# A change to a kernel

A Trainium2 kernel in Tile. Each change is traced through the code before it is run; then its result is given, and at the end why.

## The inputs

From the reference program:

~~~python
D_MODEL = 1024
BATCH = 1
SEQ = 1024
DEPTH = 1
FOX_HEADS = 8
FOX_HEAD_DIM = 64
FOX_WIDTH = FOX_HEADS * FOX_HEAD_DIM
DIFF_HEADS = 4
DIFF_QK_DIM = 64
DIFF_V_DIM = 2 * DIFF_QK_DIM
DIFF_WIDTH = DIFF_HEADS * DIFF_V_DIM
BRANCH_WIDTH = 512
N_BRANCHES = 2
BLOCK_Q = 128
ROPE_THETA = 10000.0
NORM_EPS = 1e-6
SUBLN_EPS = 1e-5
SPLIT_SIZES = [
    FOX_WIDTH,
    FOX_WIDTH,
    FOX_WIDTH,
    FOX_HEADS,
    FOX_WIDTH,
    DIFF_HEADS * 2 * DIFF_QK_DIM,
    DIFF_HEADS * 2 * DIFF_QK_DIM,
    DIFF_WIDTH,
    DIFF_WIDTH,
    N_BRANCHES * D_MODEL,
]
N_IN = sum(SPLIT_SIZES)
SPLIT_POINTS = [int(v) for v in np.cumsum(SPLIT_SIZES)[:-1]]
kernel_name = "hybrid_fox_diffattn_gated_merge"
_drawn_inputs = setup_inputs
def setup_inputs(seed: int = 0) -> dict:
    key = jax.random.key(seed)
    ks = jax.random.split(key, 13)
    f32 = jnp.float32
    x = jax.random.normal(ks[0], (BATCH, SEQ, D_MODEL), f32)
    g_pre = 1.0 + 0.1 * jax.random.normal(ks[1], (DEPTH, D_MODEL), f32)
    w_in = jax.random.normal(ks[2], (DEPTH, D_MODEL, N_IN), f32) * D_MODEL ** -0.5
    b_forget = jax.random.uniform(ks[3], (DEPTH, FOX_HEADS), f32, minval=1.0, maxval=5.0)
    lambda_q1 = 0.1 * jax.random.normal(ks[4], (DEPTH, DIFF_QK_DIM), f32)
    lambda_k1 = 0.1 * jax.random.normal(ks[5], (DEPTH, DIFF_QK_DIM), f32)
    lambda_q2 = 0.1 * jax.random.normal(ks[6], (DEPTH, DIFF_QK_DIM), f32)
    lambda_k2 = 0.1 * jax.random.normal(ks[7], (DEPTH, DIFF_QK_DIM), f32)
    g_subln = 1.0 + 0.1 * jax.random.normal(ks[8], (DEPTH, DIFF_V_DIM), f32)
    w_branch = jax.random.normal(ks[9], (DEPTH, N_BRANCHES, BRANCH_WIDTH, D_MODEL), f32) * BRANCH_WIDTH ** -0.5
    w_out = jax.random.normal(ks[10], (DEPTH, D_MODEL, D_MODEL), f32) * D_MODEL ** -0.5
    g_post = 1.0 + 0.1 * jax.random.normal(ks[11], (DEPTH, D_MODEL), f32)
    return {"x": x, "g_pre": g_pre, "w_in": w_in, "b_forget": b_forget,
            "lambda_q1": lambda_q1, "lambda_k1": lambda_k1,
            "lambda_q2": lambda_q2, "lambda_k2": lambda_k2,
            "g_subln": g_subln, "w_branch": w_branch, "w_out": w_out,
            "g_post": g_post}
def setup_inputs(seed=0):
    import zlib
    import numpy as np
    out = dict(_drawn_inputs(seed))
    spreads = {}
    factors = {'lambda_k1': 2.696, 'lambda_q2': 2.86}
    for name, (base, spread) in spreads.items():
        noise = np.random.default_rng([zlib.crc32(name.encode()), seed]).standard_normal(out[name].shape)
        drawn = base * np.exp(spread * noise) if base else spread * noise
        out[name] = __import__('jax').numpy.asarray(drawn.astype(out[name].dtype))
    for name, factor in factors.items():
        out[name] = (out[name] * factor).astype(out[name].dtype)
    return out
~~~

## The kernel

This version passes the check below. Parts that the changes do not touch are left out, as marked.

~~~python
import math
from contextlib import ExitStack
import concourse.bass as bass
import concourse.tile as tile
from concourse import mybir
from concourse.masks import make_identity
from concourse._compat import with_exitstack
F32 = mybir.dt.float32
F32R = mybir.dt.float32r
BF16 = mybir.dt.bfloat16
AF = mybir.ActivationFunctionType
ALU = mybir.AluOpType
PSUM = bass.MemoryType.PSUM
DRAM = bass.MemoryType.DRAM
P = 128
S = 1024
D = 1024
KT = D // P
NB = S // P
CH = 512
NEG = -1.0e30
SKEW = 1
YORD = ((), (0,), (1,), (2,), (3,), (4, 5), (6, 7), ())
ZFILL = ((0,), (1,), (2,), (3,), (4,), (), (5,), (6, 7))
BIG = 3.0e38
EPS = 1e-6
SUB_EPS = 1e-5
LAM_INIT = 0.8 - 0.6 * math.exp(-0.3 * 0)
QA, KA_, VA, ZA, QB, KB_, VB, ZB, GT = 0, 512, 1024, 1544, 2056, 2568, 3080, 3592, 4104
def f32(ap):
    return ap.bitcast(F32)
# ... lines 32 to 50 left out
):
    nc = tc.nc
    x2 = x[0]
    w = w_in[0]
    wb = w_branch[0]
    wo = w_out[0]
    out2 = out[0]
    const = ctx.enter_context(tc.tile_pool(name="const", bufs=1))
    small = ctx.enter_context(tc.tile_pool(name="small", bufs=4))
    dram = ctx.enter_context(tc.tile_pool(name="dram", bufs=1, space=DRAM))
    hpool = ctx.enter_context(tc.tile_pool(name="hpool", bufs=1))
    wpool = ctx.enter_context(tc.tile_pool(name="wpool", bufs=2))
    ident = const.tile([P, P], F32, name="ident")
    make_identity(nc, ident)
    identb = const.tile([P, P], BF16, name="identb")
    nc.vector.tensor_copy(identb, ident)
    maskb = const.tile([P, P], BF16, name="maskb")
# ... lines 68 to 72 left out
    mhalf = const.tile([P, 1], F32, name="mhalf")
    nc.gpsimd.memset(mhalf, -0.5)
    bf_bc = const.tile([P, 8], F32, name="bf_bc")
    gsub = const.tile([P, 1], F32, name="gsub")
    nlam = const.tile([P, 1], F32, name="nlam")
    fg = const.tile([P, NB, 8], F32, name="fg")
    hT = [[[hpool.tile([P, 4, CH], F32R, tag=f"h{part}{kh}{sh}", name=f"hT{part}{kh}{sh}")
            for sh in range(2)] for kh in range(2)] for part in range(2)]
    vb_d = dram.tile([S, 4, 256], F32, name="vb_d")
    va_d = dram.tile([S, 4, 256], F32, name="va_d")
    cum_d = dram.tile([8, S], F32, name="cum_d")
    y_d = [dram.tile([P, S], F32, name=f"y_d{t}") for t in range(8)]
    g_d = [[dram.tile([P, S], F32, name=f"g_d{d}_{b}") for b in range(2)] for d in range(KT)]
    z_d = [dram.tile([P, S], F32, name=f"z_d{t}") for t in range(8)]
    def rstd_of(dst, ss, n, eps):
        nc.gpsimd.tensor_scalar(dst, ss, 1.0 / n, eps, op0=ALU.mult, op1=ALU.add)
        nc.gpsimd.tensor_tensor(dst, dst, mhalf, op=ALU.pow)
    bigs = ExitStack()
    big = bigs.enter_context(tc.tile_pool(name="big", bufs=3))
    with ExitStack() as st:
        vw = st.enter_context(tc.tile_pool(name="vw", bufs=1))
        xp = st.enter_context(tc.tile_pool(name="xp", bufs=2))
        tps = st.enter_context(tc.tile_pool(name="tps", bufs=2, space=PSUM))
        pv1 = st.enter_context(tc.tile_pool(name="pv1", bufs=2, space=PSUM))
        g_row = vw.tile([1, D], F32, name="g_row")
        nc.sync.dma_start(g_row, g_pre[0:1])
        one1 = vw.tile([1, P], F32, name="one1")
        nc.gpsimd.memset(one1, 1.0)
        g_bc = vw.tile([P, D], F32, name="g_bc")
        for half in range(2):
            hs = slice(half * CH, (half + 1) * CH)
            tp = tps.tile([P, CH], F32, tag="tp", name=f"gbc{half}")
# ... lines 105 to 108 left out
        def load_wv(k):
            raw = xp.tile([P, 1032], F32, tag="wvraw", name=f"wvraw{k}", bufs=3)
            nc.sync.dma_start(raw[:, 0:512], w[k * P:(k + 1) * P, VB:VB + 512])
            nc.sync.dma_start(raw[:, 512:1032], w[k * P:(k + 1) * P, VA:VA + 520])
            wv_hi[k] = vw.tile([P, 1032], F32R, name=f"wvhi{k}")
            wv_lo[k] = vw.tile([P, 1032], F32R, name=f"wvlo{k}")
            for a, b in ((0, 512), (512, 1032)):
                nc.gpsimd.tensor_scalar(
                    wv_hi[k][:, a:b], raw[:, a:b], 1.0, 1.0, op0=ALU.mult, op1=ALU.mult)
                nc.vector.tensor_tensor(
                    wv_lo[k][:, a:b], raw[:, a:b], wv_hi[k][:, a:b], op=ALU.subtract)
        def x_block(i):
            xs = wpool.tile([P, D], F32, tag="wraw", name=f"xs{i}")
            nc.sync.dma_start(xs, x2[i * P:(i + 1) * P, :])
            xg = xp.tile([P, D], F32, tag="xg", name=f"xg{i}", bufs=2)
            ss = small.tile([P, 1], F32, tag="ss", name=f"ss{i}")
            nc.scalar.activation(xg, xs, AF.Square, accum_out=ss)
            rs = small.tile([P, 1], F32, tag="rs", name=f"rs{i}")
            rstd_of(rs, ss, D, EPS)
            for half in range(2):
# ... lines 129 to 131 left out
                tp = tps.tile([P, CH], F32, tag="tp", name=f"xt{i}_{half}")
# ... lines 133 to 140 left out
        def v_block(i):
# ... lines 142 to 144 left out
            ps = [
                pv1.tile([P, CH], F32, tag=f"v{n}", name=f"pv{i}_{n}")[:, 0:b - a]
# ... lines 147 to 156 left out
            sb = wpool.tile([P, 4, 256], F32R, tag="whi", name=f"vbs{i}")
# ... lines 158 to 161 left out
            sa = wpool.tile([P, 8, 128], F32R, tag="wlo", name=f"vas{i}")
# ... lines 163 to 179 left out
    def load_w(name, src, hi_act=False, lo_pool=False):
        raw = wpool.tile([P, KT, P], F32, tag="wraw", name=f"raw_{name}")
        nc.sync.dma_start(raw, src)
        hi = wpool.tile([P, KT, P], F32R, tag="whi", name=f"hi_{name}")
        lo = wpool.tile([P, KT, P], F32R, tag="wlo", name=f"lo_{name}")
        if hi_act:
            nc.scalar.copy(hi, raw)
        else:
            nc.gpsimd.tensor_scalar(hi, raw, 1.0, 1.0, op0=ALU.mult, op1=ALU.mult)
        eng = nc.gpsimd if lo_pool else nc.vector
        eng.tensor_tensor(lo, raw, hi, op=ALU.subtract)
        return hi, lo
    def w_cols(c0):
        return w[:, c0:c0 + P].rearrange("(k p) n -> p k n", p=P)
    def project(ps, wt, c):
        hi, lo = wt
        for k in range(KT):
            for a, h in ((hi, 0), (hi, 1), (lo, 0)):
                nc.tensor.matmul(
                    ps, lhsT=a[:, k, :], rhs=hT[h][k // 4][c][:, k % 4, :],
                    start=(k == 0 and a is hi and h == 0), stop=(k == KT - 1 and a is lo))
    with ExitStack() as st:
        qk = st.enter_context(tc.tile_pool(name="qk", bufs=2))
        pp = st.enter_context(tc.tile_pool(name="pp", bufs=6))
        ptp = st.enter_context(tc.tile_pool(name="ptp", bufs=3))
        stg = st.enter_context(tc.tile_pool(name="stg", bufs=2))
        pj = st.enter_context(tc.tile_pool(name="pj", bufs=2, space=PSUM))
        sps = st.enter_context(tc.tile_pool(name="sps", bufs=3, space=PSUM))
        tps = st.enter_context(tc.tile_pool(name="tps2", bufs=2, space=PSUM))
        yps = st.enter_context(tc.tile_pool(name="yps", bufs=1, space=PSUM))
        nc.sync.dma_start(gsub, g_subln.rearrange("o p -> p o"))
        nc.gpsimd.tensor_scalar(gsub, gsub, 1.0 - LAM_INIT, 1.0, op0=ALU.mult, op1=ALU.mult)
        cosT = big.tile([P, S], F32, tag="big", name="cosT")
        nc.sync.dma_start(cosT, cos_t)
        sinT = big.tile([P, S], F32, tag="big", name="sinT")
        nc.sync.dma_start(sinT, sin_t)
        dmask = big.tile([P, S], F32, tag="big", name="dmask")
# ... lines 217 to 221 left out
        def unit_proj(u):
# ... lines 223 to 225 left out
            T = {}
            for n in ("TA", "TB", "KA", "KB", "KC"):
                T[n] = qk.tile([P, S], F32R, tag=n, name=f"{n}{u}")
            def rope(ps, c, nm):
                sl = slice(c * CH, (c + 1) * CH)
                raw = stg.tile([P, CH], F32, tag="raw", name=f"raw{nm}", bufs=3)
                nc.scalar.copy(raw, ps)
                sw = stg.tile([P, CH], F32, tag="sw", name=f"sw{nm}")
                for b in range(4):
                    o = b ^ 1
                    nc.sync.dma_start(sw[b * 32:(b + 1) * 32, :], raw[o * 32:(o + 1) * 32, :])
                nc.vector.tensor_tensor(raw, raw, cosT[:, sl], op=ALU.mult)
                nc.gpsimd.tensor_tensor(sw, sw, sinT[:, sl], op=ALU.mult)
                nc.vector.tensor_tensor(raw, raw, sw, op=ALU.add)
                return raw
            def q_chunk(wt, c):
                sl = slice(c * CH, (c + 1) * CH)
                ps = pj.tile([P, CH], F32, tag="pj", name=f"pq{u}_{c}")
                project(ps, wt, c)
                src = rope(ps, c, f"q{u}_{c}") if diff else ps
                TA, TB = T["TA"], T["TB"]
                nc.scalar.copy(TA[0:64, sl], src[0:64])
                nc.vector.tensor_tensor(TA[64:128, sl], src[0:64], TA[0:64, sl], op=ALU.subtract)
                nc.scalar.copy(TB[64:128, sl], src[64:128])
                nc.vector.tensor_tensor(TB[0:64, sl], src[64:128], TB[64:128, sl], op=ALU.subtract)
            def k_chunk(wt, c):
                sl = slice(c * CH, (c + 1) * CH)
                ps = pj.tile([P, CH], F32, tag="pj", name=f"pk{u}_{c}")
                project(ps, wt, c)
                src = rope(ps, c, f"k{u}_{c}") if diff else ps
                A, B, C = T["KA"], T["KB"], T["KC"]
                nc.scalar.copy(A[0:64, sl], src[0:64])
                nc.scalar.copy(B[64:128, sl], src[64:128])
                nc.vector.tensor_tensor(C[0:64, sl], src[0:64], A[0:64, sl], op=ALU.subtract)
                nc.vector.tensor_tensor(C[64:128, sl], src[64:128], B[64:128, sl], op=ALU.subtract)
                nc.sync.dma_start(f32(A[64:128, sl]), f32(A[0:64, sl]))
                nc.sync.dma_start(f32(B[0:64, sl]), f32(B[64:128, sl]))
            box = {}
            def mk(kind, c, c0):
                def run():
                    if kind not in box:
                        box[kind] = load_w(f"{kind}{u}", w_cols(c0))
                    (q_chunk if kind == "q" else k_chunk)(box[kind], c)
                return run
# ... lines 270 to 272 left out
        def z_tasks(t):
            return spill_tasks(f"z{t}", (ZA + t * P) if t < 4 else (ZB + (t - 4) * P), z_d[t])
        def spill_tasks(nm, c0, dst):
            box = {}
            def mk(c):
                def run():
                    if not box:
                        box[0] = load_w(nm, w_cols(c0))
                    ps = pj.tile([P, CH], F32, tag="pj", name=f"p{nm}_{c}")
                    project(ps, box[0], c)
                    zs = stg.tile([P, CH], F32, tag="raw", name=f"s{nm}_{c}", bufs=3)
                    nc.scalar.copy(zs, ps)
                    nc.sync.dma_start(dst[:, c * CH:(c + 1) * CH], zs)
                return run
            return [mk(0), mk(1)]
        def pieces(i):
            n = (i + 1) * P
            if n <= CH:
                return [(0, n)]
            if n == 5 * P:
                return [(0, 3 * P), (3 * P, n)]
            return [(0, CH), (CH, n)]
        def s_row(T, m, i, bias, boff, pe_mask, nm):
            A, B = (T["TA"], T["KA"]) if m == 0 else (T["TB"], T["KB"])
            rows = slice(0, 64) if m == 0 else slice(64, 128)
            C = T["KC"]
            n = (i + 1) * P
            qs = slice(i * P, (i + 1) * P)
            pr = pp.tile([P, S], F32, tag="P", name=f"P{nm}_{m}_{i}")
            mx = small.tile([P, 2], F32, tag="mx", name=f"mx{nm}_{m}_{i}", bufs=8)
            pcs = pieces(i)
            for j, (a, b) in enumerate(pcs):
                ps = sps.tile([P, CH], F32, tag="S", name=f"S{nm}_{m}_{i}_{j}")[:, 0:b - a]
# ... lines 306 to 316 left out
            le = small.tile([P, 1], F32, tag="l", name=f"l{nm}_{m}_{i}", bufs=8)
# ... lines 318 to 321 left out
        def av(rows, g, vt, hoff, fox, evac, nm):
            yp = yps.tile([P, 2 * P], F32, tag="y", name=f"yp{nm}")
            parts = {}
            def trans(jj):
                pt = tps.tile([P, CH], F32, tag="tp", name=f"pt{nm}_{jj}")
                ph = ptp.tile([P, CH], F32R, tag="ph", name=f"ph{nm}_{jj}")
                pl = ptp.tile([P, CH], F32R, tag="pl", name=f"pl{nm}_{jj}")
# ... lines 329 to 364 left out
        def unit_attn(u, T):
            diff = u < 4
            t = u if diff else u - 4
            vt = qk.tile([P, NB, 256], F32R, tag="V", name=f"V{u}")
# ... lines 369 to 371 left out
            def load():
                nc.sync.dma_start(f32(vt), src)
                if not diff:
                    for m in range(2):
                        b = big.tile([P, S], F32, tag="big", name=f"cb{u}_{m}")
                        h = 2 * t + m
                        nc.sync.dma_start(b, cum_d[h:h + 1, :].to_broadcast([P, S]))
                        cb.append(b)
            if diff:
                def row(i, rows):
                    boff = S - (i + 1) * P
                    p1, l1 = s_row(T, 0, i, dmask, boff, False, f"d{u}")
                    p2, l2 = s_row(T, 1, i, dmask, boff, False, f"d{u}")
                    n = (i + 1) * P
                    nc.vector.tensor_tensor(l2, l2, nlam, op=ALU.mult)
                    nc.gpsimd.tensor_scalar(
                        p2[:, 0:n], p2[:, 0:n], l2, 1.0, op0=ALU.mult, op1=ALU.mult)
                    nc.vector.scalar_tensor_tensor(
                        p1[:, 0:n], p1[:, 0:n], l1, p2[:, 0:n], op0=ALU.mult, op1=ALU.add)
                    rows[i] = p1
                def evac(g):
                    def run(yp):
                        ys = stg.tile([P, 2 * P], F32, tag="ys", name=f"ys{u}_{g}")
                        nc.scalar.copy(ys, yp)
                        nc.sync.dma_start(y_d[u][:, g * 2 * P:(g + 1) * 2 * P], ys)
                    return run
# ... lines 398 to 403 left out
            else:
                ysb = {}
                def row(m, i, rows):
                    p1, l1 = s_row(T, m, i, cb[m], 0, True, f"f{u}")
                    n = (i + 1) * P
                    nc.gpsimd.tensor_scalar(
                        p1[:, 0:n], p1[:, 0:n], l1, 1.0, op0=ALU.mult, op1=ALU.mult)
                    rows[i] = p1
                def evac(m, g):
                    def run(yp):
                        if m == 0:
                            ysb[g] = stg.tile([P, 2 * P], F32, tag="ys", name=f"ys{u}_{g}")
                        tmp = stg.tile([P, 2 * P], F32, tag="yt", name=f"yt{u}_{m}_{g}", bufs=1)
                        nc.scalar.copy(tmp[64:128], yp[64:128])
                        nc.vector.tensor_tensor(
                            ysb[g][64 * m:64 * m + 64], yp[0:64], tmp[64:128], op=ALU.add)
                        if m == 1:
                            nc.sync.dma_start(y_d[u][:, g * 2 * P:(g + 1) * 2 * P], ysb[g])
                    return run
# ... lines 423 to 431 left out
        lt = pp.tile([P, 4, 64], F32, tag="P", name="lt")
        for n, v in enumerate((lq1, lk1, lq2, lk2)):
            nc.sync.dma_start(lt[:, n, :], v[0:1].to_broadcast([P, 64]))
        le = small.tile([P, 2], F32, tag="le", name="le", bufs=1)
# ... lines 436 to 443 left out
        def forget_sums():
            fgf = fg.rearrange("p a b -> p (a b)")
            fs = pp.tile([P, 4, 64], F32, tag="P", name="fs")
# ... lines 447 to 459 left out
            lf = pp.tile([8, S], F32, tag="P", name="lf")
            cum = pp.tile([8, S], F32, tag="P", name="cum")
            ones8 = pp.tile([8, S], F32, tag="P", name="ones8")
            nc.gpsimd.memset(ones8, 1.0)
            for half in range(2):
                tp = tps.tile([P, CH], F32, tag="tp", name=f"ft{half}")
# ... lines 466 to 472 left out
        T, tasks = unit_proj(0)
# ... lines 474 to 502 left out
    wx = gw.enter_context(tc.tile_pool(name="wx", bufs=2))
    tmp = gw.enter_context(tc.tile_pool(name="tmp", bufs=8))
    ydp = gw.enter_context(tc.tile_pool(name="ydp", bufs=1))
    xst = ExitStack()
    xps = xst.enter_context(tc.tile_pool(name="xps", bufs=8, space=PSUM))
    onesr = wx.tile([P, P], F32R, tag="onesr", name="onesr", bufs=1)
    nc.gpsimd.tensor_scalar(onesr, ident, 0.0, 1.0, op0=ALU.mult, op1=ALU.add)
    epsb = wx.tile([P, 1], F32, tag="epsb", name="epsb", bufs=1)
    nc.gpsimd.memset(epsb, SUB_EPS)
    def split(dst, src, hi_eng=None):
        hi, lo = dst[:, 0], dst[:, 1]
        nc.scalar.copy(hi, src)
        nc.vector.tensor_tensor(lo, src, hi, op=ALU.subtract)
    opn = [0]
    def a_operands(nm, a11, a12, a21, a22, kt, order):
        res = {}
        s = {}
        def comb(name, x, y, op):
            t = wx.tile([P, kt, P], F32, tag="comb", name=f"{name}_{nm}", bufs=3)
            (nc.gpsimd if kt == 4 else nc.vector).tensor_tensor(t, x, y, op=op)
            return t
        def src(m):
            if m in (5, 6, 3) and "1" not in s:
                s["1"] = comb("S1", a21, a22, ALU.add)
            if m in (6, 3) and "2" not in s:
                s["2"] = comb("S2", s["1"], a11, ALU.subtract)
            if m == 3:
                return comb("S4", a12, s["2"], ALU.subtract)
            if m == 7:
                return comb("S3", a11, a21, ALU.subtract)
            return {1: a11, 2: a12, 4: a22, 5: s.get("1"), 6: s.get("2")}[m]
        for m in order:
            v = src(m)
            pool, tag = ((wpool, "whi"), (wpool, "wlo"), (wx, "wop"))[opn[0] % 3]
            opn[0] += 1
            t = pool.tile([P, 2, kt, P], F32R, tag=tag, name=f"a{m}_{nm}")
            split(t, v)
            res[m] = t
        return res
    def wino(nm, a_ops, b_ops, kt, order, out11, out12, out21, out22):
        x, c = {}, {}
        def new(key):
            c[key] = tmp.tile([P, CH], F32, tag="t", name=f"c{key}_{nm}")
            return c[key]
        def add(dst, a, b):
            nc.vector.tensor_tensor(dst, a, b, op=ALU.add)
        for m in order:
            x[m] = xps.tile([P, CH], F32, tag="x", name=f"x{m}_{nm}")
            a = a_ops[m]
            bh, bl = b_ops[m]
            for k in range(kt):
                for n, (ai, bb) in enumerate(((0, bh), (0, bl), (1, bh))):
                    nc.tensor.matmul(x[m], lhsT=a[:, ai, k, :], rhs=bb[:, k, :],
                                     start=(k == 0 and n == 0), stop=(k == kt - 1 and n == 2))
            if m == 1:
                nc.scalar.copy(new("11"), x[1])
            if "u2" not in c and "11" in c and 6 in x:
                add(new("u2"), x[6], c["11"])
            if "12" not in c and "u2" in c and 5 in x:
                add(new("12"), x[5], c["u2"])
            if "u3" not in c and "12" in c and 7 in x:
                c["u3"] = c["u2"]
                add(c["u3"], x[7], c["u3"])
                add(new("22"), x[5], c["u3"])
                out22(c["22"])
            if 2 in x and "u2" in c and out11:
                add(c["11"], x[2], c["11"])
                out11(c["11"])
                out11 = None
            if 3 in x and "12" in c and out12:
                add(c["12"], x[3], c["12"])
                out12(c["12"])
                out12 = None
            if 4 in x and "22" in c and out21:
                add(c["u3"], x[4], c["u3"])
                out21(c["u3"])
                out21 = None
        assert not (out11 or out12 or out21)
    tst = ExitStack()
    tpool = tst.enter_context(tc.tile_pool(name="tpool", bufs=1))
    yz = {}
    def y_load(t):
        g = t // 2
        if t % 2 == 0:
            if t < 4:
                yz[g] = ydp.tile([P, 2, S], F32, tag=f"yd{g}", name=f"yd{g}")
            else:
                yz[g] = hpool.tile([P, 2, S], F32, tag=f"h{g - 2}01", name=f"yf{g}")
        nc.sync.dma_start(yz[g][:, t % 2, :], y_d[t])
    def y_work(t, c):
        ys = yz[t // 2][:, t % 2, c * CH:(c + 1) * CH]
        zs = tmp.tile([P, CH], F32, tag="t", name=f"zs{t}_{c}")
        nc.sync.dma_start(zs, z_d[(t + 4) % 8][:, c * CH:(c + 1) * CH])
        if t < 4:
            sq = tmp.tile([P, CH], F32, tag="t", name=f"sq{t}_{c}")
            nc.scalar.activation(sq, ys, AF.Square)
            sr = wx.tile([P, 2, CH], F32R, tag="wop", name=f"sr{t}_{c}")
            split(sr, sq)
            ps = xps.tile([P, CH], F32, tag="x", name=f"ssq{t}_{c}")
            for part in range(2):
                nc.tensor.matmul(ps, lhsT=onesr, rhs=sr[:, part], start=(part == 0), stop=(part == 1))
            nc.scalar.activation(sq, ps, AF.Sqrt, bias=epsb, scale=1.0 / P)
            nc.vector.reciprocal(sq, sq)
            nc.vector.scalar_tensor_tensor(ys, ys, gsub, sq, op0=ALU.mult, op1=ALU.mult)
        nc.gpsimd.tensor_tensor(ys, ys, zs, op=ALU.mult)
        nc.scalar.activation(zs, zs, AF.Sigmoid)
        nc.vector.tensor_tensor(ys, ys, zs, op=ALU.mult)
    def gate_out(d, br, c, g, src):
        nc.scalar.activation(g, src, AF.Sigmoid)
        nc.sync.dma_start(g_d[d][br][:, c * CH:(c + 1) * CH], g)
    def gates_plain(d):
        for br in range(2):
            wt = load_w(f"g{br}_{d}", w_cols(GT + br * D + d * P), True, True)
            for c in range(2):
                ps = xps.tile([P, CH], F32, tag="x", name=f"pg{d}_{br}_{c}")
                project(ps, wt, c)
                gate_out(d, br, c, tmp.tile([P, CH], F32, tag="t", name=f"g{d}_{br}_{c}"), ps)
    hB = {1: (0, 0), 2: (1, 0), 3: (1, 1)}
    b_ops = {m: (hT[0][kh][sh], hT[1][kh][sh]) for m, (kh, sh) in hB.items()}
    def h_combinations():
        for m in (5, 6, 7, 4):
            b_ops[m] = tuple(
                tpool.tile([P, 4, CH], F32R, tag=f"T{m}{part}", name=f"T{m}{part}")
                for part in range(2))
        for k in range(4):
            def full(kh, sh):
                t = tmp.tile([P, CH], F32, tag="t", name=f"f{kh}{sh}_{k}")
                nc.gpsimd.tensor_tensor(t, hT[0][kh][sh][:, k, :], hT[1][kh][sh][:, k, :], op=ALU.add)
                return t
            def parts(m, t):
                hi, lo = (b_ops[m][part][:, k, :] for part in range(2))
                nc.scalar.copy(hi, t)
                nc.vector.tensor_tensor(lo, t, hi, op=ALU.subtract)
            f12, f11, f22, f21 = full(0, 1), full(0, 0), full(1, 1), full(1, 0)
            nc.vector.tensor_tensor(f11, f12, f11, op=ALU.subtract)
            parts(5, f11)
            nc.vector.tensor_tensor(f11, f22, f11, op=ALU.subtract)
            parts(6, f11)
            nc.vector.tensor_tensor(f12, f22, f12, op=ALU.subtract)
            parts(7, f12)
            nc.vector.tensor_tensor(f21, f21, f11, op=ALU.subtract)
            parts(4, f21)
    def gates_pair(d, order):
        raw = []
        for br in range(2):
            r = wpool.tile([P, KT, P], F32, tag="wraw", name=f"raw{d}_{br}")
            nc.sync.dma_start(r, w_cols(GT + br * D + d * P))
            raw.append(r)
        a = a_operands(f"g{d}", raw[0][:, 0:4], raw[0][:, 4:8], raw[1][:, 0:4], raw[1][:, 4:8], 4, order)
        wino(f"g{d}", a, b_ops, 4, order,
             *(lambda t, br=br, c=c: gate_out(d, br, c, t, t) for br in range(2) for c in range(2)))
    ORD = (1, 6, 5, 7, 2, 3, 4)
# ... lines 655 to 658 left out
    for d in range(1, KT):
# ... lines 660 to 663 left out
        for t in YORD[d]:
            for c in range(2):
                y_work(t, c)
    tst.close()
    mpool = gw.enter_context(tc.tile_pool(name="mpool", bufs=1))
    mg = mpool.tile([P, KT, S], F32, name="mg")
    eslots = [(mpool, f"e{n}") for n in range(4)]
    hslots = [(hpool, f"h{part}{kh}{sh}") for kh, sh in ((0, 0), (1, 0), (1, 1)) for part in range(2)]
    def y_combinations(br, slots):
        lo, hi = (yz[2], yz[3]) if br == 0 else (yz[0], yz[1])
        b11, b12, b21, b22 = lo[:, :, 0:CH], lo[:, :, CH:S], hi[:, :, 0:CH], hi[:, :, CH:S]
        res = {}
        def parts(m, src):
            pool, tag = slots.pop(0)
            t = pool.tile([P, 2, 2, CH], F32R, tag=tag, name=f"y{m}_{br}")
            split(t, src)
            res[m] = (t[:, 0], t[:, 1])
        parts(1, b11)
        t1 = wx.tile([P, 2, CH], F32, tag="tt", name=f"t1_{br}", bufs=1)
        nc.vector.tensor_tensor(t1, b12, b11, op=ALU.subtract)
        parts(5, t1)
        nc.vector.tensor_tensor(t1, b22, t1, op=ALU.subtract)
        parts(6, t1)
        nc.vector.tensor_tensor(t1, b21, t1, op=ALU.subtract)
        parts(4, t1)
        t3 = wx.tile([P, 2, CH], F32, tag="tt", name=f"t3_{br}", bufs=1)
        nc.vector.tensor_tensor(t3, b22, b12, op=ALU.subtract)
        parts(7, t3)
        parts(2, b21)
        parts(3, b22)
        return res
    def branch_pair(br, p, yb):
        raw = wpool.tile([P, 2, 4, P], F32, tag="wraw", name=f"rawb{br}_{p}")
        for n in range(2):
            d = 2 * p + n
            nc.sync.dma_start(
                raw[:, n], wb[br][:, d * P:(d + 1) * P].rearrange("(k p) n -> p k n", p=P))
        a = a_operands(f"b{br}_{p}", raw[:, 0, 0:2], raw[:, 0, 2:4], raw[:, 1, 0:2], raw[:, 1, 2:4], 2, ORD)
        def out(n, c):
            d = 2 * p + n
            m = mg[:, d, c * CH:(c + 1) * CH]
            def run(t):
                if br == 1:
                    nc.sync.dma_start(m, g_d[d][1][:, c * CH:(c + 1) * CH])
                    nc.gpsimd.tensor_tensor(m, t, m, op=ALU.mult)
                else:
                    g = tmp.tile([P, CH], F32, tag="t", name=f"ga{d}_{c}")
                    nc.sync.dma_start(g, g_d[d][0][:, c * CH:(c + 1) * CH])
                    nc.gpsimd.tensor_tensor(g, t, g, op=ALU.mult)
                    (nc.vector if n == c else nc.gpsimd).tensor_tensor(m, m, g, op=ALU.add)
            return run
        wino(f"b{br}_{p}", a, yb, 2, ORD, out(0, 0), out(0, 1), out(1, 0), out(1, 1))
    ybr = y_combinations(1, eslots + hslots[0:3])
    for p in range(4):
        branch_pair(1, p, ybr)
    yar = y_combinations(0, hslots[3:6] + eslots)
    for p in range(4):
        branch_pair(0, p, yar)
    xst.close()
    with ExitStack() as st:
        ops = st.enter_context(tc.tile_pool(name="ops", bufs=8, space=PSUM))
        gp_bc = wx.tile([P, D], F32, tag="tt", name="gp_bc", bufs=1)
        nc.sync.dma_start(gp_bc, g_post[0:1].to_broadcast([P, D]))
        wslots = [(ydp, "yd0"), (ydp, "yd1"), hslots[0], hslots[1], hslots[2], (hpool, "h001"), (hpool, "h101"), hslots[3]]
        wo_t = {}
        for q in range(4):
            for part in range(2):
                pool, tag = wslots[2 * q + part]
                wo_t[part, q] = pool.tile([P, 2, D], F32R, tag=tag, name=f"wo{part}_{q}")
            for k in (2 * q, 2 * q + 1):
                raw = wpool.tile([P, D], F32, tag="wraw", name=f"wor{k}")
                nc.sync.dma_start(raw, wo[k * P:(k + 1) * P, :])
                hi, lo = wo_t[0, q][:, k % 2], wo_t[1, q][:, k % 2]
                nc.gpsimd.tensor_scalar(hi, raw, 1.0, 1.0, op0=ALU.mult, op1=ALU.mult)
                nc.vector.tensor_tensor(lo, raw, hi, op=ALU.subtract)
        def m_parts(i):
            res = []
            src = mg[:, :, i * P:(i + 1) * P]
            hi = wpool.tile([P, KT, P], F32R, tag="whi", name=f"mh{i}")
            lo = wpool.tile([P, KT, P], F32R, tag="wlo", name=f"ml{i}")
            nc.scalar.copy(hi, src)
            nc.vector.tensor_tensor(lo, src, hi, op=ALU.subtract)
            return hi, lo
        def finish(i, ps):
            sl = slice(i * P, (i + 1) * P)
            ss = small.tile([P, 2], F32, tag="oss", name=f"oss{i}")
            xs, o = [], []
            for e in range(2):
                es = slice(e * CH, (e + 1) * CH)
                xs.append(tmp.tile([P, CH], F32, tag="t", name=f"ox{i}_{e}"))
                nc.sync.dma_start(xs[e], x2[sl, es])
                o.append(tmp.tile([P, CH], F32, tag="t", name=f"oo{i}_{e}"))
                nc.scalar.activation(o[e], ps[e], AF.Square, accum_out=ss[:, e:e + 1])
            rs = small.tile([P, 1], F32, tag="ors", name=f"ors{i}")
            nc.vector.tensor_tensor(rs, ss[:, 0:1], ss[:, 1:2], op=ALU.add)
            rstd_of(rs, rs, D, EPS)
            for e in range(2):
                es = slice(e * CH, (e + 1) * CH)
                nc.vector.scalar_tensor_tensor(
                    o[e], ps[e], rs, gp_bc[:, es], op0=ALU.mult, op1=ALU.mult)
                eng = nc.vector if i == NB - 1 and e == 1 else nc.gpsimd
                eng.tensor_tensor(o[e], o[e], xs[e], op=ALU.add)
                nc.sync.dma_start(out2[sl, es], o[e])
        for grp in ((0, 1), (2, 3), (4, 5), (6,), (7,)):
            ps, mp = {}, {}
            for i in grp:
                mp[i] = m_parts(i)
                for e in range(2):
                    ps[i, e] = ops.tile([P, CH], F32, tag="o", name=f"po{i}_{e}")
            order = [(k, e) for k in range(KT) for e in range(2)]
            if len(grp) == 1:
                order.sort(key=lambda ke: ke[1])
            for k, e in order:
                for i in grp:
                    for a, b in ((0, 0), (0, 1), (1, 0)):
                        nc.tensor.matmul(
                            ps[i, e], lhsT=mp[i][a][:, k, :],
                            rhs=wo_t[b, k // 2][:, k % 2, e * CH:(e + 1) * CH],
                            start=(k == 0 and a == 0 and b == 0), stop=(k == KT - 1 and a == 1))
            for i in grp:
                finish(i, [ps[i, 0], ps[i, 1]])
    gw.close()
_INS = ["x", "g_pre", "w_in", "b_forget", "lambda_q1", "lambda_k1", "lambda_q2", "lambda_k2",
        "g_subln", "w_branch", "w_out", "g_post"]
_OUTS = [((1, 1024, 1024), "float32")]
def _rope_tables():
    import numpy as np
    pos = np.arange(S, dtype=np.float32)
    inv = (10000.0 ** (-np.arange(0, 64, 2, dtype=np.float32) / np.float32(64)).astype(np.float64)).astype(np.float32)
    ang = (pos[:, None] * inv[None, :]).astype(np.float64)
    c = np.cos(ang).astype(np.float32).T
    s = np.sin(ang).astype(np.float32).T
    return np.ascontiguousarray(np.concatenate([c, c, c, c])), np.ascontiguousarray(np.concatenate([-s, s, -s, s]))
def kernel(**inputs):
# ... lines 798 to 804 left out
    for name in _INS:
        a = _np.ascontiguousarray(inputs[name])
        arrays[f"in_{name}_dram"] = a
        args.append(nc.dram_tensor(f"in_{name}_dram", a.shape, _mybir.dt.from_np(a.dtype), kind="ExternalInput").ap())
    for name, a in zip(("cos", "sin"), _rope_tables()):
        arrays[f"in_{name}_dram"] = a
        args.append(nc.dram_tensor(f"in_{name}_dram", a.shape, _mybir.dt.from_np(a.dtype), kind="ExternalInput").ap())
    for i, (shape, dtype) in enumerate(_OUTS):
        dt = _mybir.dt.from_np(_np.dtype(dtype))
        args.append(nc.dram_tensor(f"out_{i}_dram", shape, dt, kind="ExternalOutput").ap())
# ... lines 815 to 819 left out
~~~

## The check

Each version is built for the chip and then run in the instruction-level simulator with its race detector on. The run must end, and the outputs must be finite and agree with the reference within bounds. A version can fail by a data race, a semaphore race, a deadlock, NaN or inf, wrong values, a read of memory that it has not written, or a refusal by the build. The simulator fills memory that was never written with NaN and refuses most reads of bytes that still belong to an earlier tile. Tile gives a tile its slot at its first write; tiles of one tag take their slots in the order in which the code first writes them, while other ready work may be reordered; a deadlock over slots is found when the kernel is built.

## Change 1, to the kernel above

~~~diff
--- before.py
+++ after.py
@@ -20,7 +20,8 @@
 CH = 512
 NEG = -1.0e30
 SKEW = 1
-YORD = ((), (0,), (1,), (2,), (3,), (4, 5), (6, 7), ())
+YORD = ((), ((0, 0),), ((0, 1), (1, 0)), ((1, 1), (2, 0)), ((2, 1), (4, 0), (4, 1)),
+        ((3, 0), (5, 0), (5, 1)), ((3, 1), (6, 0), (6, 1), (7, 0), (7, 1)), ())
 ZFILL = ((0,), (1,), (2,), (3,), (4,), (), (5,), (6, 7))
 BIG = 3.0e38
 EPS = 1e-6
@@ -509,37 +510,33 @@
     nc.gpsimd.tensor_scalar(onesr, ident, 0.0, 1.0, op0=ALU.mult, op1=ALU.add)
     epsb = wx.tile([P, 1], F32, tag="epsb", name="epsb", bufs=1)
     nc.gpsimd.memset(epsb, SUB_EPS)
-    def split(dst, src, hi_eng=None):
+    def split(dst, src, eng=nc.vector):
         hi, lo = dst[:, 0], dst[:, 1]
         nc.scalar.copy(hi, src)
-        nc.vector.tensor_tensor(lo, src, hi, op=ALU.subtract)
+        eng.tensor_tensor(lo, src, hi, op=ALU.subtract)
     opn = [0]
-    def a_operands(nm, a11, a12, a21, a22, kt, order):
-        res = {}
-        s = {}
-        def comb(name, x, y, op):
-            t = wx.tile([P, kt, P], F32, tag="comb", name=f"{name}_{nm}", bufs=3)
-            (nc.gpsimd if kt == 4 else nc.vector).tensor_tensor(t, x, y, op=op)
-            return t
-        def src(m):
-            if m in (5, 6, 3) and "1" not in s:
-                s["1"] = comb("S1", a21, a22, ALU.add)
-            if m in (6, 3) and "2" not in s:
-                s["2"] = comb("S2", s["1"], a11, ALU.subtract)
-            if m == 3:
-                return comb("S4", a12, s["2"], ALU.subtract)
-            if m == 7:
-                return comb("S3", a11, a21, ALU.subtract)
-            return {1: a11, 2: a12, 4: a22, 5: s.get("1"), 6: s.get("2")}[m]
-        for m in order:
-            v = src(m)
+    def left_operands(nm, a11, a12, a21, a22):
+        comb = {}
+        def combine(name, x, y, op):
+            if name not in comb:
+                comb[name] = wx.tile([P, 4, P], F32, tag="comb", name=f"{name}_{nm}", bufs=4)
+                nc.gpsimd.tensor_tensor(comb[name], x, y, op=op)
+            return comb[name]
+        def s1():
+            return combine("S1", a21, a22, ALU.add)
+        def s2():
+            return combine("S2", s1(), a11, ALU.subtract)
+        def get(m):
+            v = {1: lambda: a11, 2: lambda: a12, 4: lambda: a22, 5: s1, 6: s2,
+                 3: lambda: combine("S4", a12, s2(), ALU.subtract),
+                 7: lambda: combine("S3", a11, a21, ALU.subtract)}[m]()
             pool, tag = ((wpool, "whi"), (wpool, "wlo"), (wx, "wop"))[opn[0] % 3]
             opn[0] += 1
-            t = pool.tile([P, 2, kt, P], F32R, tag=tag, name=f"a{m}_{nm}")
-            split(t, v)
-            res[m] = t
-        return res
-    def wino(nm, a_ops, b_ops, kt, order, out11, out12, out21, out22):
+            t = pool.tile([P, 2, 4, P], F32R, tag=tag, name=f"a{m}_{nm}")
+            split(t, v, nc.gpsimd if m in (2, 4) else nc.vector)
+            return t
+        return get
+    def wino(nm, left, right, order, out11, out12, out21, out22):
         x, c = {}, {}
         def new(key):
             c[key] = tmp.tile([P, CH], F32, tag="t", name=f"c{key}_{nm}")
@@ -547,13 +544,12 @@
         def add(dst, a, b):
             nc.vector.tensor_tensor(dst, a, b, op=ALU.add)
         for m in order:
+            a = left(m)
             x[m] = xps.tile([P, CH], F32, tag="x", name=f"x{m}_{nm}")
-            a = a_ops[m]
-            bh, bl = b_ops[m]
-            for k in range(kt):
-                for n, (ai, bb) in enumerate(((0, bh), (0, bl), (1, bh))):
-                    nc.tensor.matmul(x[m], lhsT=a[:, ai, k, :], rhs=bb[:, k, :],
-                                     start=(k == 0 and n == 0), stop=(k == kt - 1 and n == 2))
+            for k in range(4):
+                for n, (ai, bi) in enumerate(((0, 0), (0, 1), (1, 0))):
+                    nc.tensor.matmul(x[m], lhsT=a[:, ai, k, :], rhs=right[m][bi][k],
+                                     start=(k == 0 and n == 0), stop=(k == 3 and n == 2))
             if m == 1:
                 nc.scalar.copy(new("11"), x[1])
             if "u2" not in c and "11" in c and 6 in x:
@@ -577,7 +573,11 @@
                 add(c["u3"], x[4], c["u3"])
                 out21(c["u3"])
                 out21 = None
+            yield
         assert not (out11 or out12 or out21)
+    def run_all(*gens):
+        for _ in zip(*gens):
+            pass
     tst = ExitStack()
     tpool = tst.enter_context(tc.tile_pool(name="tpool", bufs=1))
     yz = {}
@@ -618,19 +618,20 @@
                 project(ps, wt, c)
                 gate_out(d, br, c, tmp.tile([P, CH], F32, tag="t", name=f"g{d}_{br}_{c}"), ps)
     hB = {1: (0, 0), 2: (1, 0), 3: (1, 1)}
-    b_ops = {m: (hT[0][kh][sh], hT[1][kh][sh]) for m, (kh, sh) in hB.items()}
+    h_ops = {m: [[hT[part][kh][sh][:, k, :] for k in range(4)] for part in range(2)]
+             for m, (kh, sh) in hB.items()}
     def h_combinations():
         for m in (5, 6, 7, 4):
-            b_ops[m] = tuple(
-                tpool.tile([P, 4, CH], F32R, tag=f"T{m}{part}", name=f"T{m}{part}")
-                for part in range(2))
+            ts = [tpool.tile([P, 4, CH], F32R, tag=f"T{m}{part}", name=f"T{m}{part}")
+                  for part in range(2)]
+            h_ops[m] = [[t[:, k, :] for k in range(4)] for t in ts]
         for k in range(4):
             def full(kh, sh):
                 t = tmp.tile([P, CH], F32, tag="t", name=f"f{kh}{sh}_{k}")
                 nc.gpsimd.tensor_tensor(t, hT[0][kh][sh][:, k, :], hT[1][kh][sh][:, k, :], op=ALU.add)
                 return t
             def parts(m, t):
-                hi, lo = (b_ops[m][part][:, k, :] for part in range(2))
+                hi, lo = h_ops[m][0][k], h_ops[m][1][k]
                 nc.scalar.copy(hi, t)
                 nc.vector.tensor_tensor(lo, t, hi, op=ALU.subtract)
             f12, f11, f22, f21 = full(0, 1), full(0, 0), full(1, 1), full(1, 0)
@@ -648,9 +649,10 @@
             r = wpool.tile([P, KT, P], F32, tag="wraw", name=f"raw{d}_{br}")
             nc.sync.dma_start(r, w_cols(GT + br * D + d * P))
             raw.append(r)
-        a = a_operands(f"g{d}", raw[0][:, 0:4], raw[0][:, 4:8], raw[1][:, 0:4], raw[1][:, 4:8], 4, order)
-        wino(f"g{d}", a, b_ops, 4, order,
-             *(lambda t, br=br, c=c: gate_out(d, br, c, t, t) for br in range(2) for c in range(2)))
+        left = left_operands(f"g{d}", raw[0][:, 0:4], raw[0][:, 4:8], raw[1][:, 0:4], raw[1][:, 4:8])
+        run_all(wino(f"g{d}", left, h_ops, order,
+                     *(lambda t, br=br, c=c: gate_out(d, br, c, t, t)
+                       for br in range(2) for c in range(2))))
     ORD = (1, 6, 5, 7, 2, 3, 4)
     h_combinations()
     gates_plain(0)
@@ -661,127 +663,124 @@
             for t in range(4, 8):
                 y_load(t)
         gates_pair(d, ORD if d < KT - 1 else (7, 5, 6, 4, 1, 2, 3))
-        for t in YORD[d]:
-            for c in range(2):
-                y_work(t, c)
+        for t, c in YORD[d]:
+            y_work(t, c)
     tst.close()
     mpool = gw.enter_context(tc.tile_pool(name="mpool", bufs=1))
     mg = mpool.tile([P, KT, S], F32, name="mg")
-    eslots = [(mpool, f"e{n}") for n in range(4)]
-    hslots = [(hpool, f"h{part}{kh}{sh}") for kh, sh in ((0, 0), (1, 0), (1, 1)) for part in range(2)]
-    def y_combinations(br, slots):
-        lo, hi = (yz[2], yz[3]) if br == 0 else (yz[0], yz[1])
-        b11, b12, b21, b22 = lo[:, :, 0:CH], lo[:, :, CH:S], hi[:, :, 0:CH], hi[:, :, CH:S]
-        res = {}
-        def parts(m, src):
-            pool, tag = slots.pop(0)
-            t = pool.tile([P, 2, 2, CH], F32R, tag=tag, name=f"y{m}_{br}")
-            split(t, src)
-            res[m] = (t[:, 0], t[:, 1])
-        parts(1, b11)
-        t1 = wx.tile([P, 2, CH], F32, tag="tt", name=f"t1_{br}", bufs=1)
-        nc.vector.tensor_tensor(t1, b12, b11, op=ALU.subtract)
-        parts(5, t1)
-        nc.vector.tensor_tensor(t1, b22, t1, op=ALU.subtract)
-        parts(6, t1)
-        nc.vector.tensor_tensor(t1, b21, t1, op=ALU.subtract)
-        parts(4, t1)
-        t3 = wx.tile([P, 2, CH], F32, tag="tt", name=f"t3_{br}", bufs=1)
-        nc.vector.tensor_tensor(t3, b22, b12, op=ALU.subtract)
-        parts(7, t3)
-        parts(2, b21)
-        parts(3, b22)
-        return res
-    def branch_pair(br, p, yb):
-        raw = wpool.tile([P, 2, 4, P], F32, tag="wraw", name=f"rawb{br}_{p}")
-        for n in range(2):
-            d = 2 * p + n
-            nc.sync.dma_start(
-                raw[:, n], wb[br][:, d * P:(d + 1) * P].rearrange("(k p) n -> p k n", p=P))
-        a = a_operands(f"b{br}_{p}", raw[:, 0, 0:2], raw[:, 0, 2:4], raw[:, 1, 0:2], raw[:, 1, 2:4], 2, ORD)
-        def out(n, c):
-            d = 2 * p + n
-            m = mg[:, d, c * CH:(c + 1) * CH]
+    hslot = {(kh, sh): [(hpool, f"h{part}{kh}{sh}") for part in range(2)]
+             for kh in range(2) for sh in range(2)}
+    eslot = [(mpool, f"e{n}") for n in range(4)]
+    def slot(s, shape, dtype, name):
+        return s[0].tile(shape, dtype, tag=s[1], name=name)
+    yT = {}
+    for g, ss in ((2, eslot[0:2]), (3, eslot[2:4]), (0, hslot[0, 0]), (1, hslot[1, 0])):
+        yT[g] = [slot(ss[part], [P, 2, S], F32R, f"yT{part}_{g}") for part in range(2)]
+        for j in range(2):
+            nc.scalar.copy(yT[g][0][:, j], yz[g][:, j])
+            nc.vector.tensor_tensor(yT[g][1][:, j], yz[g][:, j], yT[g][0][:, j], op=ALU.subtract)
+    def branch(d, br, wt, c):
+        ps = xps.tile([P, CH], F32, tag="x", name=f"pb{d}_{br}_{c}")
+        sl = slice(c * CH, (c + 1) * CH)
+        hi, lo = wt
+        for k in range(4):
+            g = k // 2 + (2 if br == 0 else 0)
+            kk = br * 4 + k
+            for a, h in ((hi, 0), (hi, 1), (lo, 0)):
+                nc.tensor.matmul(
+                    ps, lhsT=a[:, kk, :], rhs=yT[g][h][:, k % 2, sl],
+                    start=(k == 0 and a is hi and h == 0), stop=(k == 3 and a is lo))
+        return ps
+    def merge(d, br, c, ps):
+        sl = slice(c * CH, (c + 1) * CH)
+        m = mg[:, d, sl]
+        if br == 0:
+            nc.sync.dma_start(m, g_d[d][0][:, sl])
+            nc.vector.tensor_tensor(m, ps, m, op=ALU.mult)
+        else:
+            g = tmp.tile([P, CH], F32, tag="t", name=f"gb{d}_{c}")
+            nc.sync.dma_start(g, g_d[d][1][:, sl])
+            nc.vector.tensor_tensor(g, ps, g, op=ALU.mult)
+            nc.gpsimd.tensor_tensor(m, m, g, op=ALU.add)
+    for d in range(KT):
+        wbr = load_w(f"br{d}", wb[:, :, d * P:(d + 1) * P].rearrange("a (k p) n -> p (a k) n", p=P), True, True)
+        for br in range(2):
+            for c in range(2):
+                merge(d, br, c, branch(d, br, wbr, c))
+    r_slots = {(1, 1): (ydp, "yd0"), (1, 2): (ydp, "yd1"), (2, 2): hslot[0, 1][0], (2, 1): hslot[0, 1][1]}
+    r = {}
+    for kh, eh in r_slots:
+        r[kh, eh] = slot(r_slots[kh, eh], [P, 4, CH], F32, f"wo{kh}{eh}")
+        nc.sync.dma_start(
+            r[kh, eh],
+            wo[(kh - 1) * CH:kh * CH, (eh - 1) * CH:eh * CH].rearrange("(k p) e -> p k e", p=P))
+    wo_ops = {}
+    def wo_parts(m, src, slots):
+        ts = [slot(ss, [P, 4, CH], F32R, f"wo_op{m}{part}") for part, ss in enumerate(slots)]
+        for j in range(2):
+            js = slice(2 * j, 2 * j + 2)
+            nc.scalar.copy(ts[0][:, js], src[:, js])
+            nc.vector.tensor_tensor(ts[1][:, js], src[:, js], ts[0][:, js], op=ALU.subtract)
+        wo_ops[m] = [[t[:, k, :] for k in range(4)] for t in ts]
+    def wo_sub(dst, a, b):
+        for j in range(2):
+            js = slice(2 * j, 2 * j + 2)
+            nc.gpsimd.tensor_tensor(dst[:, js], a[:, js], b[:, js], op=ALU.subtract)
+    wo_parts(1, r[1, 1], hslot[1, 1])
+    wo_sub(r[1, 1], r[1, 2], r[1, 1])
+    wo_parts(5, r[1, 1], eslot[0:2])
+    wo_sub(r[1, 1], r[2, 2], r[1, 1])
+    wo_parts(6, r[1, 1], eslot[2:4])
+    wo_sub(r[1, 2], r[2, 2], r[1, 2])
+    wo_parts(7, r[1, 2], hslot[0, 0])
+    wo_sub(r[1, 1], r[2, 1], r[1, 1])
+    wo_parts(4, r[1, 1], hslot[1, 0])
+    wo_parts(2, r[2, 1], [r_slots[1, 2], r_slots[1, 1]])
+    hi3 = slot(r_slots[2, 1], [P, 4, CH], F32R, "wo_op30")
+    lo3 = [wpool.tile([P, 2, CH], F32R, tag="wraw", name=f"wo_op31{j}") for j in range(2)]
+    for j in range(2):
+        js = slice(2 * j, 2 * j + 2)
+        nc.scalar.copy(hi3[:, js], r[2, 2][:, js])
+        nc.vector.tensor_tensor(lo3[j], r[2, 2][:, js], hi3[:, js], op=ALU.subtract)
+    wo_ops[3] = [[hi3[:, k, :] for k in range(4)], [lo3[k // 2][:, k % 2, :] for k in range(4)]]
+    gp_bc = wpool.tile([P, D], F32, tag="wlo", name="gp_bc")
+    nc.sync.dma_start(gp_bc, g_post[0:1].to_broadcast([P, D]))
+    def finish(i, o):
+        sl = slice(i * P, (i + 1) * P)
+        ss = small.tile([P, 2], F32, tag="oss", name=f"oss{i}")
+        xs = []
+        for e in range(2):
+            es = slice(e * CH, (e + 1) * CH)
+            xs.append(tmp.tile([P, CH], F32, tag="ox", name=f"ox{i}_{e}", bufs=2))
+            nc.scalar.activation(xs[e], o[e], AF.Square, accum_out=ss[:, e:e + 1])
+            nc.sync.dma_start(xs[e], x2[sl, es])
+        rs = small.tile([P, 1], F32, tag="ors", name=f"ors{i}")
+        nc.vector.tensor_tensor(rs, ss[:, 0:1], ss[:, 1:2], op=ALU.add)
+        rstd_of(rs, rs, D, EPS)
+        for e in range(2):
+            es = slice(e * CH, (e + 1) * CH)
+            nc.vector.scalar_tensor_tensor(
+                o[e], o[e], rs, gp_bc[:, es], op0=ALU.mult, op1=ALU.mult)
+            eng = nc.vector if i == NB - 1 and e == 0 else nc.gpsimd
+            eng.tensor_tensor(o[e], o[e], xs[e], op=ALU.add)
+            nc.sync.dma_start(out2[sl, es], o[e])
+    def out_pair(i, order):
+        got = {}
+        def out(n, e):
             def run(t):
-                if br == 1:
-                    nc.sync.dma_start(m, g_d[d][1][:, c * CH:(c + 1) * CH])
-                    nc.gpsimd.tensor_tensor(m, t, m, op=ALU.mult)
-                else:
-                    g = tmp.tile([P, CH], F32, tag="t", name=f"ga{d}_{c}")
-                    nc.sync.dma_start(g, g_d[d][0][:, c * CH:(c + 1) * CH])
-                    nc.gpsimd.tensor_tensor(g, t, g, op=ALU.mult)
-                    (nc.vector if n == c else nc.gpsimd).tensor_tensor(m, m, g, op=ALU.add)
+                got[n, e] = t
+                if (n, 1 - e) in got:
+                    finish(i + 4 * n, [got[n, 0], got[n, 1]])
             return run
-        wino(f"b{br}_{p}", a, yb, 2, ORD, out(0, 0), out(0, 1), out(1, 0), out(1, 1))
-    ybr = y_combinations(1, eslots + hslots[0:3])
-    for p in range(4):
-        branch_pair(1, p, ybr)
-    yar = y_combinations(0, hslots[3:6] + eslots)
-    for p in range(4):
-        branch_pair(0, p, yar)
+        def blk(n, kh):
+            return mg[:, 4 * kh:4 * kh + 4, (i + 4 * n) * P:(i + 4 * n + 1) * P]
+        left = left_operands(f"o{i}", blk(0, 0), blk(0, 1), blk(1, 0), blk(1, 1))
+        return wino(f"o{i}", left, wo_ops, order, out(0, 0), out(0, 1), out(1, 0), out(1, 1))
+    OORD = (1, 6, 5, 7, 4, 2, 3)
+    run_all(out_pair(0, OORD), out_pair(1, OORD))
+    run_all(out_pair(2, ORD))
+    run_all(out_pair(3, (1, 6, 5, 2, 3, 7, 4)))
     xst.close()
-    with ExitStack() as st:
-        ops = st.enter_context(tc.tile_pool(name="ops", bufs=8, space=PSUM))
-        gp_bc = wx.tile([P, D], F32, tag="tt", name="gp_bc", bufs=1)
-        nc.sync.dma_start(gp_bc, g_post[0:1].to_broadcast([P, D]))
-        wslots = [(ydp, "yd0"), (ydp, "yd1"), hslots[0], hslots[1], hslots[2], (hpool, "h001"), (hpool, "h101"), hslots[3]]
-        wo_t = {}
-        for q in range(4):
-            for part in range(2):
-                pool, tag = wslots[2 * q + part]
-                wo_t[part, q] = pool.tile([P, 2, D], F32R, tag=tag, name=f"wo{part}_{q}")
-            for k in (2 * q, 2 * q + 1):
-                raw = wpool.tile([P, D], F32, tag="wraw", name=f"wor{k}")
-                nc.sync.dma_start(raw, wo[k * P:(k + 1) * P, :])
-                hi, lo = wo_t[0, q][:, k % 2], wo_t[1, q][:, k % 2]
-                nc.gpsimd.tensor_scalar(hi, raw, 1.0, 1.0, op0=ALU.mult, op1=ALU.mult)
-                nc.vector.tensor_tensor(lo, raw, hi, op=ALU.subtract)
-        def m_parts(i):
-            res = []
-            src = mg[:, :, i * P:(i + 1) * P]
-            hi = wpool.tile([P, KT, P], F32R, tag="whi", name=f"mh{i}")
-            lo = wpool.tile([P, KT, P], F32R, tag="wlo", name=f"ml{i}")
-            nc.scalar.copy(hi, src)
-            nc.vector.tensor_tensor(lo, src, hi, op=ALU.subtract)
-            return hi, lo
-        def finish(i, ps):
-            sl = slice(i * P, (i + 1) * P)
-            ss = small.tile([P, 2], F32, tag="oss", name=f"oss{i}")
-            xs, o = [], []
-            for e in range(2):
-                es = slice(e * CH, (e + 1) * CH)
-                xs.append(tmp.tile([P, CH], F32, tag="t", name=f"ox{i}_{e}"))
-                nc.sync.dma_start(xs[e], x2[sl, es])
-                o.append(tmp.tile([P, CH], F32, tag="t", name=f"oo{i}_{e}"))
-                nc.scalar.activation(o[e], ps[e], AF.Square, accum_out=ss[:, e:e + 1])
-            rs = small.tile([P, 1], F32, tag="ors", name=f"ors{i}")
-            nc.vector.tensor_tensor(rs, ss[:, 0:1], ss[:, 1:2], op=ALU.add)
-            rstd_of(rs, rs, D, EPS)
-            for e in range(2):
-                es = slice(e * CH, (e + 1) * CH)
-                nc.vector.scalar_tensor_tensor(
-                    o[e], ps[e], rs, gp_bc[:, es], op0=ALU.mult, op1=ALU.mult)
-                eng = nc.vector if i == NB - 1 and e == 1 else nc.gpsimd
-                eng.tensor_tensor(o[e], o[e], xs[e], op=ALU.add)
-                nc.sync.dma_start(out2[sl, es], o[e])
-        for grp in ((0, 1), (2, 3), (4, 5), (6,), (7,)):
-            ps, mp = {}, {}
-            for i in grp:
-                mp[i] = m_parts(i)
-                for e in range(2):
-                    ps[i, e] = ops.tile([P, CH], F32, tag="o", name=f"po{i}_{e}")
-            order = [(k, e) for k in range(KT) for e in range(2)]
-            if len(grp) == 1:
-                order.sort(key=lambda ke: ke[1])
-            for k, e in order:
-                for i in grp:
-                    for a, b in ((0, 0), (0, 1), (1, 0)):
-                        nc.tensor.matmul(
-                            ps[i, e], lhsT=mp[i][a][:, k, :],
-                            rhs=wo_t[b, k // 2][:, k % 2, e * CH:(e + 1) * CH],
-                            start=(k == 0 and a == 0 and b == 0), stop=(k == KT - 1 and a == 1))
-            for i in grp:
-                finish(i, [ps[i, 0], ps[i, 1]])
     gw.close()
 _INS = ["x", "g_pre", "w_in", "b_forget", "lambda_q1", "lambda_k1", "lambda_q2", "lambda_k2",
         "g_subln", "w_branch", "w_out", "g_post"]
~~~

### Trace

1. The hunks in order.
- `YORD` becomes (t, c) pairs, eight entries.
- `split` gains `eng`. `left_operands` builds operands lazily; tag `comb` goes to bufs=4; operands rotate over `whi`, `wlo`, `wop`.
- `wino` becomes a generator, with `right[m][bi][k]` as rhs. `run_all` drives it with `zip`.
- `h_ops` replaces `b_ops`, and `gates_pair` uses the new forms.
- The branch product is now plain: `yT` in e0-e3, h000/h100 and h010/h110; PSUM tag `x`; merge into `mg`.
- The output product becomes Winograd: `r` in yd0, yd1, h001, h101; `wo_ops` in reused slots; `lo3` in `wraw`; `gp_bc` in `wlo`; `ox` in `tmp` with bufs=2. Pool `ops` is gone.

2. `YORD`: do all 16 pairs occur once? d=1: 00; d=2: 01, 10; d=3: 11, 20; d=4: 21, 40, 41; d=5: 30, 50, 51; d=6: 31, 60, 61, 70, 71. That is 16, none twice. Now t=4 is worked at d=4, formerly at d=5. The `y_load` of t=4..7 stands under a condition in a left-out line, before `gates_pair(d)`. Whether it fires by d=4 is not visible; the tags h001 and h101 it needs are free after `gates_plain(0)`, so an early load is possible. A small residue stays open.

3. Does `zip` drop work? Each generator does all seven products before its seventh `yield`. On the eighth round the first generator reaches its assert and ends, and the second is not resumed, which costs only its assert. The output callbacks run before the yields. Arguments, the lambdas included, are bound at the call. Nothing is lost.

4. Output order for `(1, 6, 5, 7, 4, 2, 3)`: m=1 makes c11, 6 makes u2, 5 makes c12, 7 turns u2 into u3 and makes c22 and fires out22; 4 fires out21, so `finish(i+4)`; 2 fires out11; 3 fires out12, so `finish(i)`. For `(1, 6, 5, 2, 3, 7, 4)`: out11 and out12 at 2 and 3, then out22 and out21. c11 has been read into u2 before x2 is added to it. All four fire.

5. Slots with two interleaved pairs. PSUM: 1a 1b 6a 6b 5a 5b 7a 7b fill eight banks; 4a needs a ninth and gets the one of x1a, whose only reader is the scalar copy. Tag `t`: c11, u2, c12, c22 times two make eight of eight, and `finish` allocates none. Tag `comb`: S1a S2a S1b S2b fill four; S3a and S3b come after the splits of m=5 release S1a and S1b; S4a and S4b come after S3 is split. Would S3b wait on S2a, which lives until m=3? Only under strict rotation; slots come from a free pool, and S1b is free by then. No cycle.

6. `gp_bc` keeps one `wlo` slot to the end. Operands then have one `wlo` slot, used every third operand, and released by matmuls already issued before the next request. `lo3` keeps both `wraw` slots; after it no `wraw` tile is requested, since `finish` loads x into `ox`. `ox`: two tiles per finish, released by its final adds; a later finish's Square waits on these, and they wait on nothing later. Closed.

7. Reuse of large slots. yz[2], yz[3] are in h001, h101; yz[0], yz[1] in yd0, yd1. `yT[0]` and `yT[1]` take h000/h100 and h010/h110, where hT is dead after the gates. `r` takes the four yz slots after the yT splits have read them. wo 1 goes to h011/h111; 5 and 6 to e0-e3, 7 to h000/h100, 4 to h010/h110, each after the last branch matmul. `wo_parts(2, r[2, 1], [r_slots[1, 2], r_slots[1, 1]])` takes yd1 and yd0: r[1,2] was last read by parts 7, r[1,1] by parts 4, both earlier. `hi3` takes h101: r[2,1] was last read by parts 2. r[2,2] remains in h001 for operand 3. Every request follows the last reader in code order.

8. Right combinations: r11 becomes r12-r11 (m=5), then r22 minus that (6), then r21 minus that (4); r12 becomes r22-r12 (7). This matches `h_combinations`. On the left, `blk(n, kh)` matches raw[n][:, 4kh:4kh+4] of the gates. In-place `wo_sub` names identical elements of source and destination.

9. Branch indices: `wb` [2,512,1024] as "a (k p) n -> p (a k) n" has a-stride 4·128·1024, four times the k-stride, so (a k) merges; tile [P,8,128]. kk = br·4+k. br=0, k=0: g=2, row t=4 (fox); k=3: g=3, t=7. br=1, k=0: g=0, t=0. Right. The start flag falls once, on k=0, hi, h=0; stop on k=3, lo. Each group has its own bank, in keeping with the Trainium skill's PSUM rule on first matmuls of a group.

10. Engine legality: `merge` reads PSUM on VectorE with one PSUM input; GpSimd touches only `m`, `g`, raw, `mg`, `r`, `o`, `xs`, all SBUF. `finish` reads SBUF sums. xs is written by Square and then by the DMA, a tracked write after write. mg is written for both c at br=0 before br=1 adds.

11. Space in bytes: hpool 65536; wpool 24576; wx comb 8192 + wop 8192 + 544 = 16928; tmp 16384 + 4096 = 20480; ydp 16384; tpool or mpool 65536. Sum 209440. Printed const about 1408 and printed small about 1056 give 211904. The Trainium skill's SBUF page gives about 208 KiB usable, 212992, so about 1088 remain for unprinted small tiles. Growth is 2048 (comb +2048, tt -4096, ox +4096). It fits on what is printed, narrowly.

12. Numerics: the plain branch product is tighter than before; the Winograd output product uses the same split as the gates, with one level of additions. No new overflow.

13. Weighing: no certain fault was found. The riskiest new access is operand 2 of `wo` over yd1 and yd0, closed by `wo_parts(7, r[1, 2], ...)` and `wo_parts(4, r[1, 1], ...)` standing before it. Remaining doubts are the narrow space and the hidden `y_load` condition. The forecast is a pass.

Verdict before the run: it passes the check (chance of passing: 80 in 100).

### Result

The version passed the check.

## Why change 1 passed

A near version deadlocked:

~~~text
DeadlockException: Deadlock detected!
Tile S2_o1_8561 (needed by I-8562, InstTensorTensor from kernel.py::523) is waiting for a slot of tag 'comb' of pool 'wx' (bufs=2); all of that tag's slots are held by S1_o1_8559, S2_o0_8539.
Tile a2_o1_8744 (needed by I-8745, InstTensorCopy from kernel.py::515) is waiting for a slot of tag 'whi' of pool 'wpool' (bufs=2); all of that tag's slots are held by a4_o0_8659, a5_o1_8599.
If the tiles on a line above must be live at the same time, raise bufs= for their tag or give some of them another tag.
  line 814, in kernel: with _tile.TileContext(nc, schedule_with_timeline_sim=True) as tc:
~~~

From that version to this one:

~~~diff
--- before.py
+++ after.py
@@ -520,5 +520,5 @@
         def combine(name, x, y, op):
             if name not in comb:
-                comb[name] = wx.tile([P, 4, P], F32, tag="comb", name=f"{name}_{nm}")
+                comb[name] = wx.tile([P, 4, P], F32, tag="comb", name=f"{name}_{nm}", bufs=4)
                 nc.gpsimd.tensor_tensor(comb[name], x, y, op=op)
             return comb[name]
@@ -744,5 +744,5 @@
         nc.vector.tensor_tensor(lo3[j], r[2, 2][:, js], hi3[:, js], op=ALU.subtract)
     wo_ops[3] = [[hi3[:, k, :] for k in range(4)], [lo3[k // 2][:, k % 2, :] for k in range(4)]]
-    gp_bc = wx.tile([P, D], F32, tag="gp", name="gp_bc", bufs=1)
+    gp_bc = wpool.tile([P, D], F32, tag="wlo", name="gp_bc")
     nc.sync.dma_start(gp_bc, g_post[0:1].to_broadcast([P, D]))
     def finish(i, o):
~~~

The tightest place is tag `comb` while `run_all(out_pair(0, OORD), out_pair(1, OORD))` alternates two products. At m=6 the code first writes S1_o0, S2_o0, S1_o1, S2_o1. S2 stays live until S4 reads it at m=3.

With the pool's two slots the message shows S1_o1 and S2_o0 holding both while S2_o1 waits. S1_o1 is read by S2_o1 itself; S2_o0 is released by S4_o0, first written later under the same tag. That is a cycle. The `whi` line follows: a5_o1 is held because its matmuls first write x5_o1, which in PSUM tag `x` comes after x6_o1, and the a6_o1 matmuls that write x6_o1 need S2_o1.

`bufs=4` gives all four a slot; the m=5 splits then free S1_o0 and S1_o1 for S3. The rule, first writes of one tag in code order, comes from the stated Tile behaviour; the message confirms the cycle.

The second hunk likely pays for it: two more `comb` slots cost 2·2048 = 4096 bytes, and `gp_bc` leaving tag `gp` returns 4096. Three slots: not run. In the earlier kernel `a_operands` built one product's operands at a time, with `bufs=3`. The near version stops in the build, so nothing reached a chip.

The trace in hindsight. The forecast was right. Step 5 decided it: four live `comb` tiles, four slots. Step 6's "used every third operand" agrees with the operand rotation in the message (49 gate operands precede, so a5_o1, a4_o0 and a2_o1 fall on `whi`); the message says nothing of its one free `wlo` slot, since the near version kept `gp_bc` in tag `gp`.

False: step 10, "GpSimd touches only": it also works on `comb` tiles, on the split parts of m=2 and m=4, on `wbr`'s parts and on `rs`; all SBUF. Step 12, "one level of additions": S4 is a12-((a21+a22)-a11), three chained.

Step 11 recounts to 211904, leaving about 1,000 of about 208 KiB; another 4096-byte `gp` tag would exceed the limit. Steps 2 and 11 rested on left-out lines; the pass settles the `y_load` doubt and the space doubt. Step 13 ranked operand 2 above `comb`.

To carry over. When two product generators are interleaved, list each shared tag's first writes in merged code order and count the tiles still needed by later first writes of that tag against its `bufs`.
